# Moving the output-projection weight split into the attention phase and keeping half of the transposed MLP input in SBUF

A Trainium2 kernel in raw Bass, reviewed for correctness before it was run.

## The reference

~~~python
import jax, jax.numpy as jnp
from jax import lax
import numpy as np
D_MODEL = 1024
BATCH = 1
SEQ = 2048
DEPTH = 1
HEAD_DIM = 64
N_HEADS_A = 8
N_KV_HEADS_A = 2
GROUP_A = N_HEADS_A // N_KV_HEADS_A
N_HEADS_B = 8
WINDOW_A = 128
DILATED_PATTERNS = ((128, 1), (512, 4), (2048, 16))
ROPE_THETA = 500000.0
ROPE_DIM = HEAD_DIM // 4
D_FF = 4 * D_MODEL
BLOCK = 128
EPS = 1e-6
WIDTH_QA = N_HEADS_A * HEAD_DIM
WIDTH_KA = N_KV_HEADS_A * HEAD_DIM
WIDTH_B = N_HEADS_B * HEAD_DIM
MIX_WIDTH = WIDTH_QA + WIDTH_B
PROJ_WIDTH = WIDTH_QA + 2 * WIDTH_KA + 3 * WIDTH_B
SPLITS = (WIDTH_QA,
          WIDTH_QA + WIDTH_KA,
          WIDTH_QA + 2 * WIDTH_KA,
          WIDTH_QA + 2 * WIDTH_KA + WIDTH_B,
          WIDTH_QA + 2 * WIDTH_KA + 2 * WIDTH_B)
kernel_name = "hymba_swa_sink_dilated_hybrid"
def rms_norm(t, gain):
    t32 = t.astype(jnp.float32)
    y = t32 * lax.rsqrt(jnp.mean(t32 * t32, axis=-1, keepdims=True) + EPS)
    return (y * gain.astype(jnp.float32)).astype(t.dtype)
def rope_tables(positions):
    inv_freq = ROPE_THETA ** (-(jnp.arange(0, ROPE_DIM, 2, dtype=jnp.float32) / ROPE_DIM))
    ang = positions.astype(jnp.float32)[..., None] * inv_freq
    return jnp.cos(ang)[:, :, None, :], jnp.sin(ang)[:, :, None, :]
def apply_partial_rope(t, cos, sin):
    rot = t[..., :ROPE_DIM].astype(jnp.float32)
    x1, x2 = rot[..., :ROPE_DIM // 2], rot[..., ROPE_DIM // 2:]
    r = jnp.concatenate([x1 * cos - x2 * sin, x2 * cos + x1 * sin], axis=-1)
    return jnp.concatenate([r.astype(t.dtype), t[..., ROPE_DIM:]], axis=-1)
def banded_attention(q, k, v, max_dist, sinks=None):
    n, L, hkv, g, dh = q.shape
    nb = -(-L // BLOCK)
    pad = nb * BLOCK - L
    q = jnp.pad(q, ((0, 0), (0, pad), (0, 0), (0, 0), (0, 0)))
    kv_pad = ((0, 0), (BLOCK, pad), (0, 0), (0, 0))
    kb = jnp.pad(k, kv_pad).reshape(n, nb + 1, BLOCK, hkv, dh)
    vb = jnp.pad(v, kv_pad).reshape(n, nb + 1, BLOCK, hkv, dh)
    kw = jnp.concatenate([kb[:, :-1], kb[:, 1:]], axis=2)
    vw = jnp.concatenate([vb[:, :-1], vb[:, 1:]], axis=2)
    qb = q.reshape(n, nb, BLOCK, hkv, g, dh)
    s = jnp.einsum('nbqhgd,nbkhd->nbhgqk', qb, kw,
                   preferred_element_type=jnp.float32) * (dh ** -0.5)
    qi = jnp.arange(BLOCK)[:, None]
    kj = jnp.arange(2 * BLOCK)[None, :]
    dist = BLOCK + qi - kj
    band = (dist >= 0) & (dist <= max_dist)
    blk = jnp.arange(nb)[:, None, None]
    mask = band[None] & ((blk > 0) | (kj[None] >= BLOCK))
    s = jnp.where(mask[:, None, None], s, -jnp.inf)
    m = jnp.max(s, axis=-1)
    if sinks is not None:
        sink = sinks.astype(jnp.float32)[:, :, None]
        m = jnp.maximum(m, sink)
    p = jnp.exp(s - m[..., None])
    den = jnp.sum(p, axis=-1)
    lse = m + jnp.log(den)
    if sinks is not None:
        den = den + jnp.exp(sink - m)
    p = p / den[..., None]
    o = jnp.einsum('nbhgqk,nbkhd->nbqhgd', p.astype(v.dtype), vw)
    o = o.reshape(n, nb * BLOCK, hkv, g, dh)[:, :L]
    lse = jnp.transpose(lse, (0, 1, 4, 2, 3)).reshape(n, nb * BLOCK, hkv, g)[:, :L]
    return o, lse
def dilated_attention(q, k, v):
    b, s, h, dh = q.shape
    outs, lses = [], []
    for window, dil in DILATED_PATTERNS:
        sub = s // dil
        def to_sub(t):
            return t.reshape(b, sub, dil, h, dh).transpose(0, 2, 1, 3, 4).reshape(b * dil, sub, h, dh)
        o, lse = banded_attention(to_sub(q)[:, :, :, None], to_sub(k), to_sub(v), window // dil)
        outs.append(o[:, :, :, 0].reshape(b, dil, sub, h, dh).transpose(0, 2, 1, 3, 4).reshape(b, s, h, dh))
        lses.append(lse[..., 0].reshape(b, dil, sub, h).transpose(0, 2, 1, 3).reshape(b, s, h))
    wts = jax.nn.softmax(jnp.stack(lses, axis=0), axis=0)
    out = sum(wts[i][..., None] * outs[i].astype(jnp.float32) for i in range(len(outs)))
    return out.astype(q.dtype)
def setup_inputs(seed: int = 0) -> dict:
    key = jax.random.key(seed)
    ks = jax.random.split(key, 14)
    f32 = jnp.float32
    x = jax.random.normal(ks[0], (BATCH, SEQ, D_MODEL), f32)
    offsets = jax.random.randint(ks[1], (BATCH, 1), 0, 4096, dtype=jnp.int32)
    positions = offsets + jnp.arange(SEQ, dtype=jnp.int32)[None, :]
    gain = lambda k, n: 1.0 + 0.1 * jax.random.normal(k, (DEPTH, n), f32)
    return {
        "x": x,
        "positions": positions,
        "attn_norm_gain": gain(ks[2], D_MODEL),
        "w_in": jax.random.normal(ks[3], (DEPTH, D_MODEL, PROJ_WIDTH), f32) * D_MODEL ** -0.5,
        "q_norm_a": gain(ks[4], HEAD_DIM),
        "k_norm_a": gain(ks[5], HEAD_DIM),
        "sinks_a": 0.5 * jax.random.normal(ks[6], (DEPTH, N_HEADS_A), f32),
        "q_norm_b": gain(ks[7], HEAD_DIM),
        "k_norm_b": gain(ks[8], HEAD_DIM),
        "w_out": jax.random.normal(ks[9], (DEPTH, MIX_WIDTH, D_MODEL), f32) * MIX_WIDTH ** -0.5,
        "mlp_norm_gain": gain(ks[10], D_MODEL),
        "w_up": jax.random.normal(ks[11], (DEPTH, D_MODEL, D_FF), f32) * D_MODEL ** -0.5,
        "w_down": jax.random.normal(ks[12], (DEPTH, D_FF, D_MODEL), f32) * D_FF ** -0.5,
    }
def reference(x, positions, attn_norm_gain, w_in, q_norm_a, k_norm_a, sinks_a,
              q_norm_b, k_norm_b, w_out, mlp_norm_gain, w_up, w_down):
    b, s, _ = x.shape
    cos, sin = rope_tables(positions)
    h = x
    for layer in range(DEPTH):
        hn = rms_norm(h, attn_norm_gain[layer])
        proj = hn @ w_in[layer]
        qa, ka, va, qb, kb, vb = jnp.split(proj, SPLITS, axis=-1)
        qa = qa.reshape(b, s, N_HEADS_A, HEAD_DIM)
        ka = ka.reshape(b, s, N_KV_HEADS_A, HEAD_DIM)
        va = va.reshape(b, s, N_KV_HEADS_A, HEAD_DIM)
        qb = qb.reshape(b, s, N_HEADS_B, HEAD_DIM)
        kb = kb.reshape(b, s, N_HEADS_B, HEAD_DIM)
        vb = vb.reshape(b, s, N_HEADS_B, HEAD_DIM)
        qa = apply_partial_rope(rms_norm(qa, q_norm_a[layer]), cos, sin)
        ka = apply_partial_rope(rms_norm(ka, k_norm_a[layer]), cos, sin)
        qb = apply_partial_rope(rms_norm(qb, q_norm_b[layer]), cos, sin)
        kb = apply_partial_rope(rms_norm(kb, k_norm_b[layer]), cos, sin)
        oa, _ = banded_attention(qa.reshape(b, s, N_KV_HEADS_A, GROUP_A, HEAD_DIM), ka, va,
                                 WINDOW_A - 1, sinks_a[layer].reshape(N_KV_HEADS_A, GROUP_A))
        ob = dilated_attention(qb, kb, vb)
        mix = jnp.concatenate([oa.reshape(b, s, WIDTH_QA), ob.reshape(b, s, WIDTH_B)], axis=-1)
        h = h + mix @ w_out[layer]
        hn = rms_norm(h, mlp_norm_gain[layer])
        h = h + jnp.square(jax.nn.relu(hn @ w_up[layer])) @ w_down[layer]
    return h
_drawn_inputs = setup_inputs
def setup_inputs(seed=0):
    import zlib
    import numpy as np
    out = dict(_drawn_inputs(seed))
    spreads = {}
    factors = {'q_norm_a': 5.175, 'k_norm_a': 4.576, 'sinks_a': 64.0, 'q_norm_b': 6.0, 'k_norm_b': 6.687}
    for name, (base, spread) in spreads.items():
        noise = np.random.default_rng([zlib.crc32(name.encode()), seed]).standard_normal(out[name].shape)
        drawn = base * np.exp(spread * noise) if base else spread * noise
        out[name] = __import__('jax').numpy.asarray(drawn.astype(out[name].dtype))
    for name, factor in factors.items():
        out[name] = (out[name] * factor).astype(out[name].dtype)
    return out
~~~

## The kernel before

This version passed the check below.

Parts that the change does not touch are left out, as marked.

~~~python
from collections import namedtuple
from contextlib import ExitStack
import concourse.bass as bass
from concourse import mybir
P = 128
F32 = mybir.dt.float32
F32R = mybir.dt.float32r
BF16 = mybir.dt.bfloat16
I32 = mybir.dt.int32
ALU = mybir.AluOpType
ACT = mybir.ActivationFunctionType
AX = mybir.AxisListType
HD = 64
HEADS_A, KV_A, HEADS_B = 8, 2, 8
GROUP_A = HEADS_A // KV_A
ROPE_HALF = HD // 4 // 2
ROPE_THETA = 500000.0
EPS = 1e-6
QK_HEADS = HEADS_A + KV_A + 2 * HEADS_B
V_HEADS = KV_A + HEADS_B
QK_W, V_W = QK_HEADS * HD, V_HEADS * HD
PAIRS = QK_HEADS // 2
TWO_PI = 6.283185307179586
MASKED = -1e30
GROUP_A_MASK, GROUP_B_MASK = 0, 1
TWO_PI_PARTS = (6.28125, 0.0019350051879882812, 3.019915981956753e-07)
START = 4
# ... lines 28 to 44 left out
def qkv_phase(nc, x, positions, freqs, attn_gain, w_in, qk_gains, qkT_d, v_d, ident):
    S, D = x.shape
    NT, KT, W = S // P, D // P, w_in.shape[2]
    CW = 384
    NC = W // CW
    SW = W // 8
    QK_CHUNK = -(-QK_W // CW)
    GROUPS = [(0, 4), (4, 8), (8, 12), (12, 13)]
    QK_LINKS = 11
    X_LINKS = 5
    N = NT
    with ExitStack() as ctx:
        def sb(name, shape, dt=F32):
            return ctx.enter_context(nc.sbuf_tensor(name, shape, dt))
        def sem(name):
            return ctx.enter_context(nc.semaphore(name))
# ... lines 61 to 77 left out
        xt_ps = ctx.enter_context(nc.psum_tensor("xt_ps", [P, 2, 4, P], F32))
        mm_ps = ctx.enter_context(nc.psum_tensor("mm_ps", [P, 4, 512], F32))
        tq_ps = ctx.enter_context(nc.psum_tensor("tq_ps", [P, 2, 4, P], F32))
# ... lines 81 to 341 left out
def constants_phase(nc, ident, ident_bf, masks):
    with ExitStack() as ctx:
        cleared = ctx.enter_context(nc.semaphore("cleared"))
        block = ctx.enter_context(nc.Block())
        @block.gpsimd
        def _(pool):
            nc.gpsimd.memset(ident[:], 0.0).then_inc(cleared, 1)
            nc.gpsimd.memset(ident_bf[:], 0.0).then_inc(cleared, 1)
            nc.gpsimd.memset(masks[:], 0.0).then_inc(cleared, 1)
            pool.wait_ge(cleared, 3)
            for m in (ident, ident_bf):
                pool.affine_select(out=m[:], in_=m[:], compare_op=ALU.not_equal, fill=1.0, base=0,
# ... lines 354 to 360 left out
FIRST, FULL, DUAL = "first", "full", "dual"
T_LAG, V_LAG = 2, 3
Q_SLOTS = 4
ROW = 2 * HD + 4
def unit_steps(eng, n0, plan, keys0, out0, visit, before={}):
    def step(local, phase, kind):
        tile = 2 * local - 32 if kind == DUAL else local
# ... lines 368 to 389 left out
                    visit(seen[::-1])
                    local += 1
                turn += 1
    for _ in range(V_LAG):
        seen.append(None)
        visit(seen[::-1])
def attention_phase(nc, qkT_d, v_d, res_a, res_b, ident, ident_bf, masks):
    S = v_d.shape[0]
    NT = S // P
    UNITS_A, UNITS_B = HEADS_A // 2, HEADS_B // 2
    PLAN_A = [((FIRST, FULL, FULL, FULL), 1), ((FULL,) * 4, 3)]
    PLAN_B = [((FIRST, FULL, FULL, FULL), 4), ((FIRST, FULL, FULL, FULL), 1), ((FULL,) * 4, 3), ((DUAL,) * 4, 2)]
    STRIDE_1, STRIDE_16 = 1, 3
    STEPS_A, STEPS_B = NT, 2 * NT + NT // 2
    B0 = UNITS_A * STEPS_A
    QA, KA, QB, KB = 0, UNITS_A, UNITS_A + KV_A // 2, UNITS_A + KV_A // 2 + UNITS_B
    with ExitStack() as ctx:
        def sb(name, shape, dt=F32):
            return ctx.enter_context(nc.sbuf_tensor(name, shape, dt))
        def sem(name):
            return ctx.enter_context(nc.semaphore(name))
        def psum(name, shape):
            return ctx.enter_context(nc.psum_tensor(name, shape, F32))
# ... lines 413 to 415 left out
        vals = sb("vals", [P, 3 * NT, 2 * HD + 2])
        qz = sb("q_tiles", [P, Q_SLOTS, 2, 2, P])
        rows_of = sb("rows_of_head", [P, 2, 1])
        prob = sb("prob", [P, 2, 4, P])
        probT = sb("probT", [P, 2, 4, P])
        res = sb("res", [P, 3 * NT, ROW])
        s_ps = psum("s_ps", [P, 2, 4, P])
        t_ps = psum("t_ps", [P, 2, 4, P])
        o_ps = psum("o_ps", [P, 2, 512])
        q_landed = [sem(f"q_landed{b}") for b in range(2)]
        kT_landed = sem("kT_landed")
        keys_landed = {r: sem(f"keys_landed{r}") for r in (1, 2)}
        vals_landed = [sem(f"vals_landed{r}") for r in range(3)]
        res_stored = sem("res_stored")
        res_free = [sem(f"res_free{r}") for r in range(3)]
        constants_written = sem("constants_written")
        keys4_ready = sem("keys4_ready")
        keys16_ready = sem("keys16_ready")
        q_ready = sem("q_ready")
        s_done = sem("s_done")
        max_done = sem("max_done")
        exp_done = sem("exp_done")
# ... lines 438 to 441 left out
        block = ctx.enter_context(nc.Block())
        def units(eng, visit, before_a=None, between=None, before_b=None, before=None):
            with eng.Fori(0, KV_A) as g:
                for e in range(2):
# ... lines 446 to 457 left out
        def _(sp):
            n_res = [0]
            def store(out, src):
                sp.dma_start(out, src).then_inc(res_stored, 16)
                n_res[0] += 1
            def free(region):
                sp.wait_ge(res_stored, 16 * n_res[0])
                sp.sem_inc(res_free[region], 1)
            for region in range(3):
                sp.sem_inc(res_free[region], 1)
            vals_pool = vals[:, :, 1:2 * HD + 1]
            sp.wait_ge(constants_written, 2)
            sp.dma_start(qT[:, 0, :], qkT_d[QA]).then_inc(q_landed[0], 16)
            for g in range(KV_A):
                region = g + 1
                tiles = slice(region * NT, (region + 1) * NT)
                for half in range(2):
                    rows = slice(half * HD, (half + 1) * HD)
                    sp.dma_start(keys[rows, tiles, :].rearrange("p t j -> p (t j)"),
                                 qkT_d[KA, g * HD:(g + 1) * HD, :]).then_inc(keys_landed[region], 16)
                for half in range(2):
                    sp.dma_start(vals[:, tiles, 1 + half * HD:1 + (half + 1) * HD],
                                 v_d[:, g * HD:(g + 1) * HD].rearrange("(t j) c -> j t c", j=P)) \
                        .then_inc(vals_landed[region], 16)
            def load_q(row, unit):
                sp.dma_start(qT[:, unit % 2, :], qkT_d[row]).then_inc(q_landed[unit % 2], 16)
            def load_kT(u):
                wait(sp, keys16_ready, u)
                sp.dma_start(kT[:], qkT_d[KB + min(u, UNITS_B - 1)]).then_inc(kT_landed, 16)
            def load_vals(u, region):
                v = v_d[:, KV_A * HD + u * P:KV_A * HD + (u + 1) * P]
                if region == 0:
                    for r in range(4):
                        sp.dma_start(vals_pool[:, 4 * r:4 * r + 4, :],
                                     v.rearrange("(b j r) c -> r j b c", r=4, j=P)[r]).then_inc(vals_landed[0], 16)
                elif region == 1:
                    sp.dma_start(keys[:, NT:2 * NT, :].rearrange("p t j -> p (t j)"), qkT_d[KB + u]) \
                        .then_inc(keys_landed[1], 16)
                    sp.dma_start(vals_pool[:, NT:2 * NT, :], v.rearrange("(t j) c -> j t c", j=P)) \
                        .then_inc(vals_landed[1], 16)
                else:
                    sp.dma_start(vals_pool[:, 2 * NT:, :], v.rearrange("(j r) c -> j r c", j=P)) \
                        .then_inc(vals_landed[2], 16)
            for u in range(UNITS_A):
                wait(sp, q_ready, STEPS_A * u)
# ... lines 503 to 510 left out
                    sp.wait_ge(o_done, START + 2 * STEPS_A)
                    load_vals(0, 1)
                sp.wait_ge(res_done, START + STEPS_A * (u + 1))
                store(res_a.rearrange("(t j) u c -> j t u c", j=P)[:, :, u, :], res[:, (u % 2) * NT:(u % 2 + 1) * NT, :])
                free(u % 2)
            load_vals(0, 2)
            for u in range(UNITS_B):
                more = u + 1 < UNITS_B
                done = B0 + STEPS_B * u
                row = lambda pattern, how, **k: res_b[pattern].rearrange(how, **k)
                sp.wait_ge(res_done, START + done + NT)
                for r in range(4):
                    store(row(1, "(b j r) u c -> r j b u c", r=4, j=P)[r, :, :, u, :], res[:, 4 * r:4 * r + 4, :])
                free(0)
                if more:
                    load_q(QB + u + 1, UNITS_A + u + 1)
                    load_vals(u + 1, 0)
                load_kT(u + 1)
                sp.wait_ge(res_done, START + done + 2 * NT)
                store(row(0, "(t j) u c -> j t u c", j=P)[:, :, u, :], res[:, NT:2 * NT, :])
                free(1)
                if more:
                    load_vals(u + 1, 1)
                sp.wait_ge(res_done, START + done + STEPS_B)
# ... lines 535 to 539 left out
        def _(pool):
            nc.gpsimd.memset(vals[:, :, 0:1], 1.0)
            nc.gpsimd.memset(vals[:, :, 2 * HD + 1:], 1.0).then_inc(constants_written, 1)
            pool.wait_ge(constants_written, 2)
            def take(n, slot, source, landed=None):
                if landed:
                    pool.wait_ge(*landed)
                wait(pool, s_done, START + n - Q_SLOTS + 1)
                full = [P, source.shape[1], 2, P]
                nc.gpsimd.tensor_tensor(qz[:, slot, 0:full[1]], source.unsqueeze(2).to_broadcast(full),
                                        rows_of[:].unsqueeze(1).to_broadcast(full), ALU.mult).then_inc(q_ready, 1)
            def contiguous(n0, parity, landed=None):
                src = qT[:, parity, :].rearrange("p (t j) -> p t j", j=P)
                with pool.Fori(0, NT // Q_SLOTS) as t4:
                    for k in range(Q_SLOTS):
                        take(n0 + Q_SLOTS * t4 + k, k, src[:, bass.ds(Q_SLOTS * t4 + k, 1), :],
                             landed if k == 0 else None)
            with pool.Fori(0, KV_A) as g:
                for e in range(2):
                    contiguous(STEPS_A * (2 * g + e), e, (q_landed[e], 16 * g + 16))
            with pool.Fori(0, UNITS_B // 2) as u2:
                for par in range(2):
                    n0 = B0 + STEPS_B * (2 * u2 + par)
                    landed = (q_landed[par], 16 * (UNITS_A // 2 + u2) + 16)
                    q4 = qT[:, par, :].rearrange("p (b j r) -> p r b j", r=4, j=P)
                    q16 = qT[:, par, :].rearrange("p (j r) -> p r j", j=P)
                    with pool.Fori(0, 4) as r:
                        for b in range(4):
                            take(n0 + 4 * r + b, b, q4[:, bass.ds(r, 1), b, :], landed if b == 0 else None)
                    contiguous(n0 + NT, par)
                    with pool.Fori(0, NT // 8) as t:
                        for k in range(4):
                            take(n0 + 2 * NT + 4 * t + k, k, q16[:, bass.ds(8 * t + 2 * k, 2), :])
        @block.tensor
        def _(pe):
            started(pe, s_done, t_done, o_done)
            def visit(steps, group):
# ... lines 577 to 623 left out
                            for k, rhs in enumerate(v):
                                tile = 2 * a + e if s.kind == DUAL else 2 * e + 2 - len(v) + k
                                last = nc.tensor.matmul(out, probT[:, s.slot, tile, :], rhs, start=(k == 0),
                                                        stop=(k == len(v) - 1))
                    last.then_inc(o_done, 1)
            def before_a(g, e):
                for region in (1, 2):
                    pe.wait_ge(keys_landed[region], 32)
                    pe.wait_ge(vals_landed[region], 32)
            def before_b(u):
                pe.wait_ge(keys4_ready, u + 1)
                pe.wait_ge(vals_landed[0], 64 * u + 64)
            def before_stride_1(u):
                pe.wait_ge(keys_landed[1], 32 + 16 * u + 16)
                pe.wait_ge(vals_landed[1], 32 + 16 * u + 16)
            def before_stride_16(u):
                pe.wait_ge(keys16_ready, u + 1)
                pe.wait_ge(vals_landed[2], 32 + 16 * u + 16)
            units(pe, visit, before_a, None, before_b, {STRIDE_1: before_stride_1, STRIDE_16: before_stride_16})
        @block.vector
        def _(dve):
            for e in range(2):
                for half in range(2):
                    last = nc.vector.memset(rows_of[half * HD:(half + 1) * HD, e, :], 1.0 if e == half else 0.0)
            last.then_inc(constants_written, 1)
            started(dve, probT_done)
            def visit(steps, group):
# ... lines 651 to 678 left out
        def _(act):
            started(act, exp_done, res_done)
            def visit(steps, group):
# ... lines 682 to 695 left out
                if s:
                    act.wait_ge(o_done, START + s.n + 1)
                    n = 2 if s.kind == DUAL else 1
                    nc.scalar.activation(res[:, bass.ds(s.out, n), 0:ROW - 2],
                                         o_ps[:, s.slot, 0:n * (ROW - 2)].rearrange("p (t c) -> p t c", t=n),
                                         ACT.Copy).then_inc(res_done, 1)
            def regroup_4(u):
                act.wait_ge(kT_landed, 16 * u + 16)
                nc.scalar.activation(keys[:, 0:NT, :].rearrange("p (r b) j -> p r b j", r=4),
                                     kT[:].rearrange("p (b j r) -> p r b j", r=4, j=P), ACT.Copy) \
                    .then_inc(keys4_ready, 1)
            def regroup_16(u):
                nc.scalar.activation(keys[:, 2 * NT:, :], kT[:].rearrange("p (j r) -> p r j", j=P), ACT.Copy) \
                    .then_inc(keys16_ready, 1)
            units(act, visit, None, lambda: regroup_4(0), None, {STRIDE_1: regroup_16, STRIDE_16: lambda u: regroup_4(u + 1)})
def output_phase(nc, x, res_a, res_b, sinks, w_out, mlp_gain, h_d, hnT_hi_d, hnT_lo_d, ident):
    S, D = x.shape
    N, KT, OC = S // P, D // P, D // 512
    UNITS = HEADS_A // 2
    SHIFTS = 3
    LINKS = 5
    with ExitStack() as ctx:
        def sb(name, shape, dt=F32):
            return ctx.enter_context(nc.sbuf_tensor(name, shape, dt))
        def sem(name):
            return ctx.enter_context(nc.semaphore(name))
        def psum(name, shape):
            return ctx.enter_context(nc.psum_tensor(name, shape, F32))
        w_hi = sb("w_out_hi", [P, KT, D], F32R)
        w_lo = sb("w_out_lo", [P, KT, D], F32R)
        stage = sb("w_out_stage", [P, 2, D])
        ra = sb("res_a_tile", [P, 2, UNITS, ROW])
        rb = sb("res_b_tile", [P, 2, 3, UNITS, ROW])
        xt = sb("x_tile", [P, 2, D])
        neg_sink = sb("neg_sink", [P, UNITS, 2])
        gain = sb("mlp_gain_rows", [P, D])
        shift = sb("shift", [P, 5, UNITS, 2])
# ... lines 733 to 743 left out
        hT_lo = sb("hnT_lo_tile", [P, KT, P], F32R)
        mt_ps = psum("mt_ps", [P, 2, 4, P])
        mm_ps = psum("out_ps", [P, 2, 512])
        ht_ps = psum("ht_ps", [P, 2, 4, P])
        const_landed = sem("const_landed3")
        sink_ready = sem("sink_ready")
        w_landed = [sem(f"w_out_landed{b}") for b in range(2)]
        w_hi_done, w_lo_done = sem("w_out_hi_done"), sem("w_out_lo_done")
        res_landed = [sem(f"res_landed{b}") for b in range(2)]
        x_landed = [sem(f"x_landed3{b}") for b in range(2)]
        pool_steps = sem("pool_steps")
        shift_steps = sem("shift_steps")
        factor_ready = sem("factor_ready")
        sums_ready = sem("sums_ready")
# ... lines 758 to 764 left out
        hn_ready = sem("hn_ready")
        ht_done = sem("ht_done")
        hT_hi_done, hT_lo_done = sem("hT_hi_done"), sem("hT_lo_done")
        h_stored = [sem(f"h_stored{b}") for b in range(2)]
        hT_stored = sem("hT_stored")
        block = ctx.enter_context(nc.Block())
        def loop(eng, step):
            in_pairs(eng, 4, N - 2, N + 2, step)
        @block.sync
        def _(sp):
            def load(t, par):
                rows = bass.ds(t * P, P)
                sp.dma_start(ra[:, par], res_a[rows]).then_inc(res_landed[par], 16)
                sp.dma_start(rb[:, par], res_b[:, rows].rearrange("k p u c -> p k u c")).then_inc(res_landed[par], 16)
            def load_x(t, par):
                sp.dma_start(xt[:, par, :], x[bass.ds(t * P, P), :]).then_inc(x_landed[par], 16)
            sp.dma_start(neg_sink[:].rearrange("p u e -> p (u e)"), sinks.to_broadcast([P, 2 * UNITS])) \
                .then_inc(const_landed, 16)
            load(0, 0)
            load_x(0, 0)
            sp.dma_start(gain[:], mlp_gain.to_broadcast([P, D])).then_inc(const_landed, 16)
            for k in range(KT):
                wait(sp, w_lo_done, k - 1)
                sp.dma_start(stage[:, k % 2, :], w_out[:, k, :]).then_inc(w_landed[k % 2], 16)
            def step(i, par):
                if inside(i, N - 1):
                    wait(sp, mix_ready, i)
                    load(i + 1, 1 - par)
                m, mp, q = i - 1, 1 - par, i - 2
                if inside(m, N):
                    wait(sp, h_ready, OC * m + OC)
                    sp.dma_start(h_d[bass.ds(m * P, P), :], h[:, mp, :]).then_inc(h_stored[mp], 16)
                if inside(i, N - 1):
                    load_x(i + 1, 1 - par)
                if inside(q, N):
                    wait(sp, hT_lo_done, 2 * q + 2)
                    sp.dma_start(hnT_hi_d[bass.ds(q, 1)].rearrange("t p k n -> p (t k) n"), hT_hi[:].bitcast(F32)).then_inc(hT_stored, 16)
                    sp.dma_start(hnT_lo_d[bass.ds(q, 1)].rearrange("t p k n -> p (t k) n"), hT_lo[:].bitcast(F32)).then_inc(hT_stored, 16)
            loop(sp, step)
            sp.wait_ge(hT_stored, 32 * N)
            for b in range(2):
                sp.wait_ge(h_stored[b], 8 * N)
        @block.gpsimd
        def _(pool):
            def step(i, par):
                if not inside(i, N):
                    return
                links = [0]
                def link(ins):
                    links[0] += 1
                    ins.then_inc(pool_steps, 1)
                    pool.wait_ge(pool_steps, 3 * i + links[0])
                a, b = ra[:, par], rb[:, par]
                pool.wait_ge(factor_ready, i + 1)
                full = [P, UNITS, 2, HD + 1]
                heads = [t[:, :, 0:ROW - 2].rearrange("p u (e c) -> p u e c", e=2) for t in (b[:, 0], b[:, 1], b[:, 2], a)]
# ... lines 821 to 827 left out
                link(nc.gpsimd.tensor_tensor(b[:, 0, :, 0:ROW - 2], b[:, 0, :, 0:ROW - 2], b[:, 2, :, 0:ROW - 2],
                                             ALU.add))
                pool.wait_ge(inv_ready, i + 1)
                wait(pool, mt_done, 2 * i)
                out = mix[:].rearrange("p (g u e c) -> p g u e c", g=2, u=UNITS, e=2)
                for g, t in enumerate((a, b[:, 0])):
# ... lines 834 to 838 left out
        def _(act):
            def factors(t):
                act.wait_ge(shift_steps, SHIFTS * t + SHIFTS)
                wait(act, pool_steps, 3 * t)
                nc.scalar.activation(factor[:], shift[:], ACT.Exp).then_inc(factor_ready, 1)
            factors(0)
            for k in range(KT):
                act.wait_ge(w_landed[k % 2], 16 * (k // 2) + 16)
                nc.scalar.activation(w_hi[:, k, :], stage[:, k % 2, :], ACT.Copy).then_inc(w_hi_done, 1)
            def step(i, par):
                if inside(i, N):
                    wait(act, mm_done, OC * i - OC)
                    for b in range(2):
                        wait(act, mt_done, 2 * i + b + 1)
                        nc.scalar.activation(mT_hi[:, par, 4 * b:4 * b + 4, :], mt_ps[:, b], ACT.Copy) \
                            .then_inc(mT_hi_done, 1)
                if inside(i, N - 1):
                    factors(i + 1)
                q = i - 2
                if inside(q, N):
                    wait(act, hT_stored, 32 * q)
                    for b in range(2):
                        wait(act, ht_done, 2 * q + b + 1)
                        nc.scalar.activation(hT_hi[:, 4 * b:4 * b + 4, :], ht_ps[:, b], ACT.Copy) \
                            .then_inc(hT_hi_done, 1)
                m, mp = i - 1, 1 - par
                if inside(m, N):
                    wait(act, h_ready, OC * m + OC)
                    nc.scalar.activation(junk[:], h[:, mp, :], ACT.Square, accum_out=ss[:, 0:1]).then_inc(h_sumsq, 1)
                    wait(act, h_dve, LINKS * m + 1)
# ... lines 869 to 871 left out
        def _(dve):
            dve.wait_ge(const_landed, 32)
            nc.vector.tensor_scalar(neg_sink[:], neg_sink[:], -1.0, None, ALU.mult).then_inc(sink_ready, 1)
            dve.wait_ge(sink_ready, 1)
            def shifts(t, par):
                steps = [0]
                def link(ins):
# ... lines 879 to 890 left out
                    last = nc.vector.tensor_tensor(shift[:, 2 + k], low[:, 1], nb[k], ALU.subtract)
                last.then_inc(shift_steps, 1)
            def inverse(t, par):
                wait(dve, pool_steps, 3 * t + 3)
                nc.vector.reciprocal(inv[:, 0], ra[:, par, :, 0:ROW - 2:ROW - 3])
                nc.vector.reciprocal(inv[:, 1], rb[:, par, 0, :, 0:ROW - 2:ROW - 3]).then_inc(inv_ready, 1)
            for k in range(KT):
                if k == 0:
                    shifts(0, 0)
                dve.wait_ge(w_hi_done, k + 1)
                nc.vector.tensor_tensor(w_lo[:, k, :], stage[:, k % 2, :], w_hi[:, k, :].bitcast(F32), ALU.subtract) \
                    .then_inc(w_lo_done, 1)
            inverse(0, 0)
            def step(i, par):
                if inside(i, N):
                    if inside(i, N - 1):
                        shifts(i + 1, 1 - par)
                    for b in range(2):
                        wait(dve, mT_hi_done, 2 * i + b + 1)
                        nc.vector.tensor_tensor(mT_lo[:, par, 4 * b:4 * b + 4, :], mt_ps[:, b],
                                                mT_hi[:, par, 4 * b:4 * b + 4, :].bitcast(F32),
                                                ALU.subtract).then_inc(mT_lo_done, 1)
                q = i - 2
                if inside(q, N):
                    for b in range(2):
                        wait(dve, hT_hi_done, 2 * q + b + 1)
                        nc.vector.tensor_tensor(hT_lo[:, 4 * b:4 * b + 4, :], ht_ps[:, b],
                                                hT_hi[:, 4 * b:4 * b + 4, :].bitcast(F32),
                                                ALU.subtract).then_inc(hT_lo_done, 1)
                m, mp = i - 1, 1 - par
                if not inside(m, N):
                    if isinstance(i, int) and i == 0:
                        inverse(1, 1)
                    return
# ... lines 925 to 949 left out
        def _(pe):
            def step(i, par):
# ... lines 952 to 965 left out
                            last = nc.tensor.transpose(ht_ps[:, b, k, :], hn[:, (4 * b + k) * P:(4 * b + k + 1) * P],
                                                       ident[:])
                        last.then_inc(ht_done, 1)
                m, mp = i - 1, 1 - par
                if inside(m, N):
                    wait(pe, mT_lo_done, 2 * m + 2)
                    if isinstance(m, int) and m == 0:
                        pe.wait_ge(w_lo_done, KT)
                    for c in range(OC):
                        cols = slice(c * 512, (c + 1) * 512)
                        wait(pe, h_ready, OC * m + c - 1)
                        for k in range(KT):
                            nc.tensor.matmul(mm_ps[:, c], mT_hi[:, mp, k, :], w_hi[:, k, cols], start=(k == 0), stop=False)
                            nc.tensor.matmul(mm_ps[:, c], mT_hi[:, mp, k, :], w_lo[:, k, cols], start=False, stop=False)
                            last = nc.tensor.matmul(mm_ps[:, c], mT_lo[:, mp, k, :], w_hi[:, k, cols], start=False,
                                                    stop=(k == KT - 1))
                        last.then_inc(mm_done, 1)
            loop(pe, step)
def mlp_phase(nc, h_d, hnT_hi_d, hnT_lo_d, w_up, w_down, out):
    S, D = out.shape
    KT, FT = D // P, w_up.shape[0]
    HALVES = 2
    TOK = S // HALVES
    TT, TC = TOK // P, TOK // 512
    FB = 4
    BLOCKS = FT // FB
    OC = D // 512
    UPS, DOWNS = FB * TC, TT * OC
    PIECES = 2 * FB
    with ExitStack() as ctx:
        def sb(name, shape, dt=F32):
            return ctx.enter_context(nc.sbuf_tensor(name, shape, dt))
        def sem(name):
            return ctx.enter_context(nc.semaphore(name))
        def psum(name, shape):
            return ctx.enter_context(nc.psum_tensor(name, shape, F32))
        hn_hi = sb("hn_hi", [P, TT, KT, P], F32R)
        hn_lo = sb("hn_lo", [P, TT, KT, P], F32R)
        y = sb("y", [P, TT, D])
        up_hi = sb("up_hi", [P, FB, KT, P], F32R)
        up_lo = sb("up_lo", [P, FB, KT, P], F32R)
        down_hi = sb("down_hi", [P, FB, D], F32R)
        down_lo = sb("down_lo", [P, FB, D], F32R)
        stage = sb("w_stage", [P, 2, KT * P])
        act_hi = sb("hidden_hi", [P, FB, TOK], F32R)
        act_lo = sb("hidden_lo", [P, FB, TOK], F32R)
        hid = sb("hidden", [P, 2, 512])
        up_ps = psum("up_ps", [P, 4, 512])
        down_ps = psum("down_ps", [P, 4, 512])
# ... lines 1015 to 1024 left out
        def piece(g, n):
            return FB + PIECES * g + n
        def halves(eng, body, at_half=None):
            for half in range(HALVES):
                if at_half:
# ... lines 1030 to 1034 left out
        def _(sp):
# ... lines 1036 to 1040 left out
            def load_piece(count, slot, source):
                wait(sp, w_lo_done, count - 1)
                sp.dma_start(stage[:, slot, :], source).then_inc(w_landed[slot], 16)
            def load_hn(half):
                sp.dma_start(hn_hi[:].bitcast(F32), hn_hi_halves[half]).then_inc(hn_landed, 16)
                sp.dma_start(hn_lo[:].bitcast(F32), hn_lo_halves[half]).then_inc(hn_landed, 16)
            load_hn(0)
            for m in range(FB):
                load_piece(m, m % 2, up_tiles[m * P:(m + 1) * P, :])
            sp.dma_start(y[:], h_halves[0]).then_inc(y_landed, 16)
            def body(g, b, half, last):
                for j in range(FB):
                    load_piece(piece(g, j), j % 2, w_down[bass.ds((b * FB + j) * P, P), :])
                if last and half + 1 < HALVES:
                    sp.wait_ge(up_done, UPS * BLOCKS * (half + 1))
                    load_hn(half + 1)
                for m in range(FB):
# ... lines 1058 to 1061 left out
                if last:
                    for t in range(TT):
                        sp.wait_ge(y_added, START + DOWNS * g + OC * (t + 1))
                        sp.dma_start(out_tiles[half, t], y[:, t, :]).then_inc(out_stored, 16)
                    sp.wait_ge(out_stored, 16 * TT * (half + 1))
                    if half + 1 < HALVES:
                        sp.dma_start(y[:], h_halves[half + 1]).then_inc(y_landed, 16)
            halves(sp, body)
        def split_target(n):
# ... lines 1071 to 1075 left out
        def _(act):
            started(act, relu_done)
            def split(count, n):
                hi, _ = split_target(n)
                act.wait_ge(w_landed[n % 2], 8 * (count - n % 2) + 16)
                nc.scalar.activation(hi, stage[:, n % 2, :], ACT.Copy).then_inc(w_hi_done, 1)
            for m in range(FB):
                split(m, FB + m)
            def body(g, b, half, last):
                for m in range(FB):
                    for c in range(TC):
# ... lines 1087 to 1101 left out
        def _(dve):
            started(dve, hid_lo_done, y_added)
            def split(count, n):
                hi, lo = split_target(n)
                dve.wait_ge(w_hi_done, count + 1)
                nc.vector.tensor_tensor(lo, stage[:, n % 2, :], hi.bitcast(F32), ALU.subtract).then_inc(w_lo_done, 1)
            for m in range(FB):
                split(m, FB + m)
            def body(g, b, half, last):
                for m in range(FB):
                    for c in range(TC):
# ... lines 1113 to 1119 left out
                        nc.vector.tensor_tensor(act_lo[:, m, cols], hid[:, k % 2, :], act_hi[:, m, cols].bitcast(F32),
                                                ALU.subtract).then_inc(hid_lo_done, 1)
                    split(piece(g, m), m)
                for t in range(TT):
                    for c in range(OC):
                        k = t * OC + c
                        if k == 0:
                            dve.wait_ge(y_landed, 16 * (half + 1))
                        wait(dve, down_done, START + DOWNS * g + k + 1)
                        part = y[:, t, c * 512:(c + 1) * 512]
                        nc.vector.tensor_tensor(part, down_ps[:, k % 4, :], part, ALU.add).then_inc(y_added, 1)
                        if k % 4 == 1 and (not last or half + 1 < HALVES):
                            split(piece(g, FB + k // 4), FB + k // 4)
            halves(dve, body)
        @block.tensor
        def _(pe):
            def three(out, stat, mov, first, last):
                nc.tensor.matmul(out, stat[0], mov[0], start=first, stop=False)
                nc.tensor.matmul(out, stat[0], mov[1], start=False, stop=False)
                return nc.tensor.matmul(out, stat[1], mov[0], start=False, stop=last)
            def body(g, b, half, last):
                pe.wait_ge(hn_landed, 32 * (half + 1))
                for m in range(FB):
                    wait(pe, w_lo_done, piece(g, m - FB + 1))
                    for c in range(TC):
                        k = m * TC + c
                        tiles = slice(c * TT // TC, (c + 1) * TT // TC)
                        wait(pe, relu_done, START + UPS * g + k - 3)
# ... lines 1148 to 1150 left out
                        ins.then_inc(up_done, 1)
                wait(pe, w_lo_done, piece(g, FB))
                for t in range(TT):
                    if t % (TT // TC) == 0:
                        wait(pe, hid_lo_done, START + UPS * g + (FB - 1) * TC + t * TC // TT + 1)
                    for c in range(OC):
                        k = t * OC + c
# ... lines 1158 to 1165 left out
def hybrid_decoder_layer(nc, x, positions, freqs, attn_gain, w_in, q_gain_a, k_gain_a, q_gain_b, k_gain_b, sinks,
                         w_out, mlp_gain, w_up, w_down, out):
    S, D = x.shape
    units = HEADS_A // 2
    qkT_d = nc.dram_tensor("qkT_scratch", [PAIRS, P, S], F32).ap()
    v_d = nc.dram_tensor("v_scratch", [S, V_W], F32).ap()
    res_a = nc.dram_tensor("res_a_scratch", [S, units, ROW], F32).ap()
    res_b = nc.dram_tensor("res_b_scratch", [3, S, units, ROW], F32).ap()
    h_d = nc.dram_tensor("h_scratch", [S, D], F32).ap()
    hnT_hi_d = nc.dram_tensor("hnT_hi_scratch", [S // P, P, D // P, P], F32).ap()
    hnT_lo_d = nc.dram_tensor("hnT_lo_scratch", [S // P, P, D // P, P], F32).ap()
    with ExitStack() as ctx:
        ident = ctx.enter_context(nc.sbuf_tensor("ident", [P, P], F32))
        ident_bf = ctx.enter_context(nc.sbuf_tensor("ident_bf", [P, P], BF16))
        masks = ctx.enter_context(nc.sbuf_tensor("masks", [P, 2, 2 * P], BF16))
        constants_phase(nc, ident, ident_bf, masks)
        qkv_phase(nc, x, positions, freqs, attn_gain, w_in, (q_gain_a, k_gain_a, q_gain_b, k_gain_b), qkT_d, v_d,
                  ident)
        attention_phase(nc, qkT_d, v_d, res_a, res_b, ident, ident_bf, masks)
        output_phase(nc, x, res_a, res_b, sinks, w_out, mlp_gain, h_d, hnT_hi_d, hnT_lo_d, ident)
        mlp_phase(nc, h_d, hnT_hi_d, hnT_lo_d, w_up, w_down, out)
def kernel(x, positions, attn_norm_gain, w_in, q_norm_a, k_norm_a, sinks_a, q_norm_b, k_norm_b, w_out,
           mlp_norm_gain, w_up, w_down):
    import numpy as np
    import concourse.bacc as bacc
    from concourse import mybir as mb
    from concourse.bass_utils import run_bass_kernel_spmd as run
# ... lines 1193 to 1219 left out
    args = [nc.dram_tensor(name, a.shape, mb.dt.from_np(a.dtype), kind="ExternalInput").ap()
            for name, a in arrays.items()]
    out = nc.dram_tensor("layer_out", (seq, d_model), mb.dt.float32, kind="ExternalOutput").ap()
# ... lines 1223 to 1226 left out
~~~

## The change

The output-projection weights are loaded and split into F32R high and low parts by GpSimd during attention, two K-tiles per dilated unit, so the output phase starts with them resident. The first half of the normalised, transposed hidden state stays in SBUF across the output and MLP phases, and only the second half passes through DRAM. The MLP reuses the output-weight space for its up and down weight blocks. In attention, the first unit on TensorE waits only for its own key/value region.

~~~diff
--- before.py
+++ after.py
@@ -392,9 +392,9 @@
                 turn += 1
     for _ in range(V_LAG):
         seen.append(None)
         visit(seen[::-1])
-def attention_phase(nc, qkT_d, v_d, res_a, res_b, ident, ident_bf, masks):
+def attention_phase(nc, qkT_d, v_d, res_a, res_b, w_out, w_hi, w_lo, ident, ident_bf, masks):
     S = v_d.shape[0]
     NT = S // P
     UNITS_A, UNITS_B = HEADS_A // 2, HEADS_B // 2
     PLAN_A = [((FIRST, FULL, FULL, FULL), 1), ((FULL,) * 4, 3)]
@@ -418,8 +418,9 @@
         rows_of = sb("rows_of_head", [P, 2, 1])
         prob = sb("prob", [P, 2, 4, P])
         probT = sb("probT", [P, 2, 4, P])
         res = sb("res", [P, 3 * NT, ROW])
+        w_stage = sb("w_out_stage", [P, 2, w_out.shape[2]])
         s_ps = psum("s_ps", [P, 2, 4, P])
         t_ps = psum("t_ps", [P, 2, 4, P])
         o_ps = psum("o_ps", [P, 2, 512])
         q_landed = [sem(f"q_landed{b}") for b in range(2)]
@@ -427,8 +428,10 @@
         keys_landed = {r: sem(f"keys_landed{r}") for r in (1, 2)}
         vals_landed = [sem(f"vals_landed{r}") for r in range(3)]
         res_stored = sem("res_stored")
         res_free = [sem(f"res_free{r}") for r in range(3)]
+        w_landed = sem("w_out_landed")
+        w_rounded, w_split = sem("w_out_rounded"), sem("w_out_split")
         constants_written = sem("constants_written")
         keys4_ready = sem("keys4_ready")
         keys16_ready = sem("keys16_ready")
         q_ready = sem("q_ready")
@@ -480,8 +483,11 @@
                                  v_d[:, g * HD:(g + 1) * HD].rearrange("(t j) c -> j t c", j=P)) \
                         .then_inc(vals_landed[region], 16)
             def load_q(row, unit):
                 sp.dma_start(qT[:, unit % 2, :], qkT_d[row]).then_inc(q_landed[unit % 2], 16)
+            def load_w(u):
+                wait(sp, w_split, u)
+                sp.dma_start(w_stage[:], w_out[:, 2 * u:2 * u + 2, :]).then_inc(w_landed, 16)
             def load_kT(u):
                 wait(sp, keys16_ready, u)
                 sp.dma_start(kT[:], qkT_d[KB + min(u, UNITS_B - 1)]).then_inc(kT_landed, 16)
             def load_vals(u, region):
@@ -513,8 +519,9 @@
                 sp.wait_ge(res_done, START + STEPS_A * (u + 1))
                 store(res_a.rearrange("(t j) u c -> j t u c", j=P)[:, :, u, :], res[:, (u % 2) * NT:(u % 2 + 1) * NT, :])
                 free(u % 2)
             load_vals(0, 2)
+            load_w(0)
             for u in range(UNITS_B):
                 more = u + 1 < UNITS_B
                 done = B0 + STEPS_B * u
                 row = lambda pattern, how, **k: res_b[pattern].rearrange(how, **k)
@@ -524,8 +531,9 @@
                 free(0)
                 if more:
                     load_q(QB + u + 1, UNITS_A + u + 1)
                     load_vals(u + 1, 0)
+                    load_w(u + 1)
                 load_kT(u + 1)
                 sp.wait_ge(res_done, START + done + 2 * NT)
                 store(row(0, "(t j) u c -> j t u c", j=P)[:, :, u, :], res[:, NT:2 * NT, :])
                 free(1)
@@ -553,8 +561,16 @@
                 with pool.Fori(0, NT // Q_SLOTS) as t4:
                     for k in range(Q_SLOTS):
                         take(n0 + Q_SLOTS * t4 + k, k, src[:, bass.ds(Q_SLOTS * t4 + k, 1), :],
                              landed if k == 0 else None)
+            def split_w(u):
+                pool.wait_ge(w_landed, 16 * u + 16)
+                pool.wait_ge(constants_written, 2)
+                rounded = w_hi[:, bass.ds(2 * u, 2), :]
+                nc.gpsimd.tensor_copy(rounded, w_stage[:]).then_inc(w_rounded, 1)
+                pool.wait_ge(w_rounded, u + 1)
+                nc.gpsimd.tensor_tensor(w_lo[:, bass.ds(2 * u, 2), :], w_stage[:], rounded.bitcast(F32),
+                                        ALU.subtract).then_inc(w_split, 1)
             with pool.Fori(0, KV_A) as g:
                 for e in range(2):
                     contiguous(STEPS_A * (2 * g + e), e, (q_landed[e], 16 * g + 16))
             with pool.Fori(0, UNITS_B // 2) as u2:
@@ -566,8 +582,9 @@
                     with pool.Fori(0, 4) as r:
                         for b in range(4):
                             take(n0 + 4 * r + b, b, q4[:, bass.ds(r, 1), b, :], landed if b == 0 else None)
                     contiguous(n0 + NT, par)
+                    split_w(2 * u2 + par)
                     with pool.Fori(0, NT // 8) as t:
                         for k in range(4):
                             take(n0 + 2 * NT + 4 * t + k, k, q16[:, bass.ds(8 * t + 2 * k, 2), :])
         @block.tensor
@@ -626,11 +643,10 @@
                                 last = nc.tensor.matmul(out, probT[:, s.slot, tile, :], rhs, start=(k == 0),
                                                         stop=(k == len(v) - 1))
                     last.then_inc(o_done, 1)
             def before_a(g, e):
-                for region in (1, 2):
-                    pe.wait_ge(keys_landed[region], 32)
-                    pe.wait_ge(vals_landed[region], 32)
+                pe.wait_ge(keys_landed[1 + e], 32)
+                pe.wait_ge(vals_landed[1 + e], 32)
             def before_b(u):
                 pe.wait_ge(keys4_ready, u + 1)
                 pe.wait_ge(vals_landed[0], 64 * u + 64)
             def before_stride_1(u):
@@ -707,12 +723,13 @@
             def regroup_16(u):
                 nc.scalar.activation(keys[:, 2 * NT:, :], kT[:].rearrange("p (j r) -> p r j", j=P), ACT.Copy) \
                     .then_inc(keys16_ready, 1)
             units(act, visit, None, lambda: regroup_4(0), None, {STRIDE_1: regroup_16, STRIDE_16: lambda u: regroup_4(u + 1)})
-def output_phase(nc, x, res_a, res_b, sinks, w_out, mlp_gain, h_d, hnT_hi_d, hnT_lo_d, ident):
+def output_phase(nc, x, res_a, res_b, sinks, w_hi, w_lo, mlp_gain, h_d, hn_hi, hn_lo, hnT_hi_d, hnT_lo_d, ident):
     S, D = x.shape
     N, KT, OC = S // P, D // P, D // 512
     UNITS = HEADS_A // 2
+    KEPT = hn_hi.shape[1]
     SHIFTS = 3
     LINKS = 5
     with ExitStack() as ctx:
         def sb(name, shape, dt=F32):
@@ -720,11 +737,8 @@
         def sem(name):
             return ctx.enter_context(nc.semaphore(name))
         def psum(name, shape):
             return ctx.enter_context(nc.psum_tensor(name, shape, F32))
-        w_hi = sb("w_out_hi", [P, KT, D], F32R)
-        w_lo = sb("w_out_lo", [P, KT, D], F32R)
-        stage = sb("w_out_stage", [P, 2, D])
         ra = sb("res_a_tile", [P, 2, UNITS, ROW])
         rb = sb("res_b_tile", [P, 2, 3, UNITS, ROW])
         xt = sb("x_tile", [P, 2, D])
         neg_sink = sb("neg_sink", [P, UNITS, 2])
@@ -746,10 +760,8 @@
         mm_ps = psum("out_ps", [P, 2, 512])
         ht_ps = psum("ht_ps", [P, 2, 4, P])
         const_landed = sem("const_landed3")
         sink_ready = sem("sink_ready")
-        w_landed = [sem(f"w_out_landed{b}") for b in range(2)]
-        w_hi_done, w_lo_done = sem("w_out_hi_done"), sem("w_out_lo_done")
         res_landed = [sem(f"res_landed{b}") for b in range(2)]
         x_landed = [sem(f"x_landed3{b}") for b in range(2)]
         pool_steps = sem("pool_steps")
         shift_steps = sem("shift_steps")
@@ -767,10 +779,12 @@
         hT_hi_done, hT_lo_done = sem("hT_hi_done"), sem("hT_lo_done")
         h_stored = [sem(f"h_stored{b}") for b in range(2)]
         hT_stored = sem("hT_stored")
         block = ctx.enter_context(nc.Block())
+        def target(q, kept, staged):
+            return kept[:, bass.ds(q, 1)].rearrange("p t k n -> p (t k) n") if inside(q, KEPT) else staged[:]
         def loop(eng, step):
-            in_pairs(eng, 4, N - 2, N + 2, step)
+            in_pairs(eng, 4, KEPT + 2, N + 2, step)
         @block.sync
         def _(sp):
             def load(t, par):
                 rows = bass.ds(t * P, P)
@@ -782,11 +796,8 @@
                 .then_inc(const_landed, 16)
             load(0, 0)
             load_x(0, 0)
             sp.dma_start(gain[:], mlp_gain.to_broadcast([P, D])).then_inc(const_landed, 16)
-            for k in range(KT):
-                wait(sp, w_lo_done, k - 1)
-                sp.dma_start(stage[:, k % 2, :], w_out[:, k, :]).then_inc(w_landed[k % 2], 16)
             def step(i, par):
                 if inside(i, N - 1):
                     wait(sp, mix_ready, i)
                     load(i + 1, 1 - par)
@@ -795,14 +806,14 @@
                     wait(sp, h_ready, OC * m + OC)
                     sp.dma_start(h_d[bass.ds(m * P, P), :], h[:, mp, :]).then_inc(h_stored[mp], 16)
                 if inside(i, N - 1):
                     load_x(i + 1, 1 - par)
-                if inside(q, N):
+                if inside(q, N) and not inside(q, KEPT):
                     wait(sp, hT_lo_done, 2 * q + 2)
                     sp.dma_start(hnT_hi_d[bass.ds(q, 1)].rearrange("t p k n -> p (t k) n"), hT_hi[:].bitcast(F32)).then_inc(hT_stored, 16)
                     sp.dma_start(hnT_lo_d[bass.ds(q, 1)].rearrange("t p k n -> p (t k) n"), hT_lo[:].bitcast(F32)).then_inc(hT_stored, 16)
             loop(sp, step)
-            sp.wait_ge(hT_stored, 32 * N)
+            sp.wait_ge(hT_stored, 32 * (N - KEPT))
             for b in range(2):
                 sp.wait_ge(h_stored[b], 8 * N)
         @block.gpsimd
         def _(pool):
@@ -841,11 +852,8 @@
                 act.wait_ge(shift_steps, SHIFTS * t + SHIFTS)
                 wait(act, pool_steps, 3 * t)
                 nc.scalar.activation(factor[:], shift[:], ACT.Exp).then_inc(factor_ready, 1)
             factors(0)
-            for k in range(KT):
-                act.wait_ge(w_landed[k % 2], 16 * (k // 2) + 16)
-                nc.scalar.activation(w_hi[:, k, :], stage[:, k % 2, :], ACT.Copy).then_inc(w_hi_done, 1)
             def step(i, par):
                 if inside(i, N):
                     wait(act, mm_done, OC * i - OC)
                     for b in range(2):
@@ -855,12 +863,13 @@
                 if inside(i, N - 1):
                     factors(i + 1)
                 q = i - 2
                 if inside(q, N):
-                    wait(act, hT_stored, 32 * q)
+                    if not inside(q, KEPT):
+                        wait(act, hT_stored, 32 * (q - KEPT))
                     for b in range(2):
                         wait(act, ht_done, 2 * q + b + 1)
-                        nc.scalar.activation(hT_hi[:, 4 * b:4 * b + 4, :], ht_ps[:, b], ACT.Copy) \
+                        nc.scalar.activation(target(q, hn_hi, hT_hi)[:, 4 * b:4 * b + 4, :], ht_ps[:, b], ACT.Copy) \
                             .then_inc(hT_hi_done, 1)
                 m, mp = i - 1, 1 - par
                 if inside(m, N):
                     wait(act, h_ready, OC * m + OC)
@@ -893,14 +902,9 @@
             def inverse(t, par):
                 wait(dve, pool_steps, 3 * t + 3)
                 nc.vector.reciprocal(inv[:, 0], ra[:, par, :, 0:ROW - 2:ROW - 3])
                 nc.vector.reciprocal(inv[:, 1], rb[:, par, 0, :, 0:ROW - 2:ROW - 3]).then_inc(inv_ready, 1)
-            for k in range(KT):
-                if k == 0:
-                    shifts(0, 0)
-                dve.wait_ge(w_hi_done, k + 1)
-                nc.vector.tensor_tensor(w_lo[:, k, :], stage[:, k % 2, :], w_hi[:, k, :].bitcast(F32), ALU.subtract) \
-                    .then_inc(w_lo_done, 1)
+            shifts(0, 0)
             inverse(0, 0)
             def step(i, par):
                 if inside(i, N):
                     if inside(i, N - 1):
@@ -913,10 +917,10 @@
                 q = i - 2
                 if inside(q, N):
                     for b in range(2):
                         wait(dve, hT_hi_done, 2 * q + b + 1)
-                        nc.vector.tensor_tensor(hT_lo[:, 4 * b:4 * b + 4, :], ht_ps[:, b],
-                                                hT_hi[:, 4 * b:4 * b + 4, :].bitcast(F32),
+                        nc.vector.tensor_tensor(target(q, hn_lo, hT_lo)[:, 4 * b:4 * b + 4, :], ht_ps[:, b],
+                                                target(q, hn_hi, hT_hi)[:, 4 * b:4 * b + 4, :].bitcast(F32),
                                                 ALU.subtract).then_inc(hT_lo_done, 1)
                 m, mp = i - 1, 1 - par
                 if not inside(m, N):
                     if isinstance(i, int) and i == 0:
@@ -968,10 +972,8 @@
                         last.then_inc(ht_done, 1)
                 m, mp = i - 1, 1 - par
                 if inside(m, N):
                     wait(pe, mT_lo_done, 2 * m + 2)
-                    if isinstance(m, int) and m == 0:
-                        pe.wait_ge(w_lo_done, KT)
                     for c in range(OC):
                         cols = slice(c * 512, (c + 1) * 512)
                         wait(pe, h_ready, OC * m + c - 1)
                         for k in range(KT):
@@ -980,9 +982,9 @@
                             last = nc.tensor.matmul(mm_ps[:, c], mT_lo[:, mp, k, :], w_hi[:, k, cols], start=False,
                                                     stop=(k == KT - 1))
                         last.then_inc(mm_done, 1)
             loop(pe, step)
-def mlp_phase(nc, h_d, hnT_hi_d, hnT_lo_d, w_up, w_down, out):
+def mlp_phase(nc, h_d, hn_hi, hn_lo, hnT_hi_d, hnT_lo_d, w_up, w_down, w_space, out):
     S, D = out.shape
     KT, FT = D // P, w_up.shape[0]
     HALVES = 2
     TOK = S // HALVES
@@ -998,15 +1000,11 @@
         def sem(name):
             return ctx.enter_context(nc.semaphore(name))
         def psum(name, shape):
             return ctx.enter_context(nc.psum_tensor(name, shape, F32))
-        hn_hi = sb("hn_hi", [P, TT, KT, P], F32R)
-        hn_lo = sb("hn_lo", [P, TT, KT, P], F32R)
         y = sb("y", [P, TT, D])
-        up_hi = sb("up_hi", [P, FB, KT, P], F32R)
-        up_lo = sb("up_lo", [P, FB, KT, P], F32R)
-        down_hi = sb("down_hi", [P, FB, D], F32R)
-        down_lo = sb("down_lo", [P, FB, D], F32R)
+        up_hi, up_lo = (w_space[0][:, b * FB:(b + 1) * FB, :].rearrange("p m (k n) -> p m k n", n=P) for b in range(2))
+        down_hi, down_lo = (w_space[1][:, b * FB:(b + 1) * FB, :] for b in range(2))
         stage = sb("w_stage", [P, 2, KT * P])
         act_hi = sb("hidden_hi", [P, FB, TOK], F32R)
         act_lo = sb("hidden_lo", [P, FB, TOK], F32R)
         hid = sb("hidden", [P, 2, 512])
@@ -1043,9 +1041,8 @@
                 sp.dma_start(stage[:, slot, :], source).then_inc(w_landed[slot], 16)
             def load_hn(half):
                 sp.dma_start(hn_hi[:].bitcast(F32), hn_hi_halves[half]).then_inc(hn_landed, 16)
                 sp.dma_start(hn_lo[:].bitcast(F32), hn_lo_halves[half]).then_inc(hn_landed, 16)
-            load_hn(0)
             for m in range(FB):
                 load_piece(m, m % 2, up_tiles[m * P:(m + 1) * P, :])
             sp.dma_start(y[:], h_halves[0]).then_inc(y_landed, 16)
             def body(g, b, half, last):
@@ -1137,9 +1134,10 @@
                 nc.tensor.matmul(out, stat[0], mov[0], start=first, stop=False)
                 nc.tensor.matmul(out, stat[0], mov[1], start=False, stop=False)
                 return nc.tensor.matmul(out, stat[1], mov[0], start=False, stop=last)
             def body(g, b, half, last):
-                pe.wait_ge(hn_landed, 32 * (half + 1))
+                if half:
+                    pe.wait_ge(hn_landed, 32 * half)
                 for m in range(FB):
                     wait(pe, w_lo_done, piece(g, m - FB + 1))
                     for c in range(TC):
                         k = m * TC + c
@@ -1180,11 +1178,14 @@
         masks = ctx.enter_context(nc.sbuf_tensor("masks", [P, 2, 2 * P], BF16))
         constants_phase(nc, ident, ident_bf, masks)
         qkv_phase(nc, x, positions, freqs, attn_gain, w_in, (q_gain_a, k_gain_a, q_gain_b, k_gain_b), qkT_d, v_d,
                   ident)
-        attention_phase(nc, qkT_d, v_d, res_a, res_b, ident, ident_bf, masks)
-        output_phase(nc, x, res_a, res_b, sinks, w_out, mlp_gain, h_d, hnT_hi_d, hnT_lo_d, ident)
-        mlp_phase(nc, h_d, hnT_hi_d, hnT_lo_d, w_up, w_down, out)
+        w_space = [ctx.enter_context(nc.sbuf_tensor(f"w_space{b}", [P, D // P, D], F32R)) for b in range(2)]
+        attention_phase(nc, qkT_d, v_d, res_a, res_b, w_out, *w_space, ident, ident_bf, masks)
+        hn_hi, hn_lo = (ctx.enter_context(nc.sbuf_tensor(f"hn_{part}", [P, S // P // 2, D // P, P], F32R))
+                        for part in ("hi", "lo"))
+        output_phase(nc, x, res_a, res_b, sinks, *w_space, mlp_gain, h_d, hn_hi, hn_lo, hnT_hi_d, hnT_lo_d, ident)
+        mlp_phase(nc, h_d, hn_hi, hn_lo, hnT_hi_d, hnT_lo_d, w_up, w_down, w_space, out)
 def kernel(x, positions, attn_norm_gain, w_in, q_norm_a, k_norm_a, sinks_a, q_norm_b, k_norm_b, w_out,
            mlp_norm_gain, w_up, w_down):
     import numpy as np
     import concourse.bacc as bacc
~~~

## The check

The check is the build for the chip, then a run in the instruction-level simulator with its race detector on. The run must end, and the outputs must be finite and agree with the reference within bounds. The ways it can end:

A. it passes
B. a data race: two accesses to the same memory (SBUF, PSUM or DRAM) that nothing orders, a PSUM bank conflict among them
C. a semaphore race: a wait that different increments can meet, or an increment or clear that is not ordered with a wait and can change what the wait sees
D. deadlock or hang: instructions wait on each other for ever, whether the build finds the cycle, the simulator stops, or the run times out
E. NaN or inf turns up in an output or on the way
F. wrong values: finite, but they differ from the reference by more than the check allows
G. a read of memory that was never written or still holds another tile's data, or an access out of bounds
H. the build refuses the kernel: no space, an operand or instruction that the hardware rules do not allow, or a check of the builder such as low-precision accumulation
I. the chip stops the program with an error

## The review, before the run

**SBUF space**
- MLP: `w_space` and `hn_*` hold 128 KiB. With `y` 32, `stage` 8, `act_*` 32, `hid` 4 and about 1.75 of constants, that is about 205.75 KiB, the same total as the version that passed.
- Output phase: 128 KiB, plus roughly 71 KiB of visible and inferable buffers, plus constants gives about 201 KiB.
- Attention: about 187 KiB including `w_space` and `w_stage`.
- All are under the roughly 208 KiB usable that the Trainium skill's SBUF page gives.

**`w_stage`, `w_hi`, `w_lo`**
- SP loads block u after `wait(sp, w_split, u)`, so the previous split has finished reading the single stage.
- Pool waits `w_landed >= 16*u+16`. Only one load is in flight, so no other DMA can fill that count.
- The subtraction follows `pool.wait_ge(w_rounded, u + 1)`, which orders the GpSimd read after the GpSimd write across cores.
- Four splits of two K-tiles cover all eight. The repeated `constants_written` wait is already met and harmless.
- TensorE reads the result in the next phase, ordered by the block boundary, as with `ident`.

**Deadlock through SP**
- In unit u, SP now stops at `load_w(u + 1)` until `split_w(u)` finishes, which delays `load_kT(u + 1)`.
- Pool reaches `split_w(u)` after its stride-1 takes. The last take needs only steps through n0+2NT-5 on `s_done`.
- TensorE's stride-1 inputs and the free `res` region were supplied in the previous SP iteration, or in the A loop for u=0.
- ScalarE needs the next `kT` only in `regroup_4(u+1)`, before the first stride-16 step, after it has done the `Exp` of all stride-1 steps.
- `load_w(u)` was issued one iteration earlier, so `w_landed` is reachable. No cycle.

**Narrower `before_a` wait**
- Unit (g,e) uses region g+1, while the wait names 1+e, which looks wrong at first.
- At (0,0) it waits for region 1, which is needed. At (0,1) it waits for region 2, before any g=1 unit reads it. Safe.
- The reload of region 1 still follows `o_done >= START + 2*STEPS_A`.

**Kept and staged halves**
- With KEPT=8, `in_pairs(eng, 4, KEPT + 2, N + 2, step)` makes the dynamic range i=4..9, so q=2..7, all kept. This relies on `inside` being true for register values, as its existing uses require.
- Static q=0,1 are kept and q=8..15 are staged. `hn_*` is written exactly for tiles 0..7.
- Stores: eight tiles times two DMAs times 16 is 256, equal to `32 * (N - KEPT)`.
- Before overwriting `hT_hi` for q, ScalarE waits `32 * (q - KEPT)`, every store issued so far. VectorE's `hT_lo` write follows through `hT_hi_done`.
- `load_x` and `load` depend on `h_ready` and `mix_ready`, not on the removed store waits.

**MLP**
- Half 0 needs no DMA. Half 1 waits `32 * half` = 32, which matches its two loads.
- That reload follows `up_done` for all of half 0. It reads DRAM tiles 8..15, all written and waited for in the output phase.
- The up and down views are disjoint slices `0:4` and `4:8` of each weight buffer. The `(k n)` rearrangement preserves the layout.

**Output start-up**
- `shifts(0, 0)` still precedes the factors and `inverse(0, 0)`. The visible waits on the removed weight semaphores are gone with their producers.

**Operands and numerics**
- The split is still `hi = round(w)`, `lo = w - hi`, written as F32R.
- GpSimd touches no PSUM here. VectorE's low-part subtraction has only one PSUM input.
- `bass.ds(q, 1)` with the `(t k)` merge matches the earlier DRAM use. Bounds are 0..7.

Least trust: GpSimd writing F32R at a register-held offset, including `rounded.bitcast(F32)`. The visible code previously did this rounding on ScalarE and the subtraction on VectorE. Nothing shown forbids it on GpSimd.

Chances: A 83%, B 4%, C 2%, D 3%, E 1%, F 2%, G 1%, H 3%, I 1%.

Forecast: A.

## The result

The version passed the check.

## Which parts matter

Each of these was run through the same check:

- the change without its part at lines 517 to 632 (from `for u in range(UNITS_B):`) of the kernel before: read memory that it had not written, or went out of bounds ("RuntimeError: Attempt to read data for sbuf tensor w_space0 (id: 26) accessed memory that's potentially conflicting with /   - w_in_hi (line 58, ")

## Why

The pass is a fact. Most of the explanation below is read from the code, and one run with a part left out decides one point.

**Who fills the weight space.** Without the part at lines 517 to 632, the simulator refused a read of `w_space0`, whose bytes were "potentially conflicting with" `w_in_hi`. That part holds both `load_w` calls, the definition and call of `split_w`, and the narrower `before_a`. The message shows that `w_space0` lies on bytes of a `qkv_phase` tensor and that nothing had filled the bytes read by then. In the full version `load_w(0)` and three calls of `load_w(u + 1)` make four loads. Four calls of `split_w` write `bass.ds(2 * u, 2)` for u = 0 to 3, which is all eight K-tiles.

**One stage, one semaphore.** `wait(sp, w_split, u)` stands before each load, so only one load is in flight. The DMA page of the Trainium skill says that two DMAs in flight on one semaphore can meet a wait early, and here `pool.wait_ge(w_landed, 16 * u + 16)` cannot be met so. Without the `w_split` wait, the next load could overwrite `w_stage` while `split_w` still reads it, and the counts could mix. Not run.

**No cycle through SP.** `load_w(u + 1)` waits for `split_w(u)`, which stands after Pool's stride-1 takes. The last of these waits for steps through n0 + 2·NT − 5. The stride-1 inputs for unit u were loaded before SP stops there: in the A loop for u = 0, in the previous iteration afterwards.

**Counts after KEPT = 8.**
- Eight staged tiles give 8 · 2 · 16 = 256 on `hT_stored`, which equals `32 * (N - KEPT)`. Leaving the final wait at `32 * N` would ask for 512 and hang. Not run.
- At q = 8 ScalarE waits for `32 * (q - KEPT)` = 0. Had `32 * q` stayed, ScalarE would wait for 256 before its copy into `hT_hi`. SP's first store stands behind `hT_lo_done` ≥ 18, which needs VectorE, which needs that copy. ScalarE would wait for SP, and SP for ScalarE through VectorE. Not run.
- With `KEPT + 2` = 10 the register loop gives q = 2 to 7, all kept. With the old bound `N - 2` it would reach q = 11, beyond the eight tiles of `hn_hi`, if `inside` is true for register values. The bodies of `inside` and `in_pairs` are left out. Not run.

**MLP start.** `load_hn(0)` is gone, and so is TensorE's wait in half 0. Had `32 * (half + 1)` stayed, TensorE would wait at the head of `body` for 32. The only load that could supply it, `load_hn(1)`, stands behind `up_done` of all of half 0, which TensorE itself raises later. Not run.

**`before_a`.** Unit (0, 0) waits for region 1 and unit (0, 1) for region 2. So both are waited for before g = 1 reads region 2.

**Space.** The MLP holds about 205.75 KiB per partition, the same as before, because `w_space` and `hn_*` replace tensors of equal size.

**Not settled.** No run isolates the semaphore counts, the `KEPT` arithmetic, the removed waits or the `before_a` change. The cut run removes the `before_a` change together with the weight split, so it says nothing about `before_a` alone. That the end of a block orders one phase's writes before the next phase's reads fits the pass, but no line shows it.

## On a chip

Nothing shown settles how a chip's GpSimd rounds when it writes F32R, on which the high and low split rests. The Trainium skill's GPSIMD page puts a two-input GpSimd add at about half VectorE's speed, so the time the split adds between Pool's query takes is also open.

## The review in hindsight

The forecast was right. The step that the runs bear on is the count "Four splits of two K-tiles cover all eight". The pass fits it, and the cut run shows that without those loads and splits `w_space0` is read before anything has filled it. The deadlock trace through `load_w(u + 1)` and the `hT_stored` count of 256 closed two possible hangs with numbers.

The place named for least trust, GpSimd writing F32R at a register-held offset, built and gave values within bounds.

One reason holds but names more than this case needs. The review said that the `w_rounded` wait orders the GpSimd read after the write "across cores". Each Q7 core serves the same 16 partitions of both instructions. `rounded` and `w_stage` start at partition 0 and cover all 128, so of `rounded` a core reads only what it wrote itself. The wait still orders the two instructions; whether the check or a chip needs it was not run.

## What to carry to other kernels

When the filling of a buffer moves into an earlier phase, count that the new writers cover every slice its later reader takes. The cut run shows that an unfilled buffer can lie on an earlier phase's bytes, and that the simulator then refuses the read. For one staging buffer reloaded on one semaphore, check that a wait holds each reload until the last read of the buffer is done, and that no other DMA in flight can fill the count waited for, because two in flight can meet a count early.
